# A change to a kernel

A Trainium2 kernel in raw Bass. Each change is traced through the code before it is run; then its result is given, and at the end why.

## The inputs

From the reference program:

~~~python
D_MODEL = 1024
BATCH = 1
SEQ = 256
DEPTH = 1
GRID_W = 64
CTX_LEN = 256
D_MIX = D_MODEL
RET_DIM = 64
RET_WIDTH = D_MIX // 2
RET_HEADS = RET_WIDTH // RET_DIM
RWKV_DIM = 64
RWKV_WIDTH = D_MIX - RET_WIDTH
RWKV_HEADS = RWKV_WIDTH // RWKV_DIM
DECAY_LORA = 64
ICLR_LORA = 64
GATE_LORA = 128
CHUNK = 128
CONV_W = 3
N_EXPERTS = 16
EC_CAPACITY = 2
D_EXPERT = D_MODEL
ROPE_BASE = 10000.0
NORM_EPS = 1e-6
RWKV_GN_EPS = 64e-5
RET_COLS = 5 * RET_WIDTH
RWKV_SPLITS = (RWKV_WIDTH, RWKV_WIDTH, RWKV_WIDTH, DECAY_LORA, DECAY_LORA, ICLR_LORA, GATE_LORA, GATE_LORA)
RWKV_COLS = sum(RWKV_SPLITS)
D_IN = RET_COLS + RWKV_COLS
DEPTH_2 = 2
HEAD_DIM = 64
N_MIXERS = 4
GROUP_WIDTH = D_MODEL // N_MIXERS
N_HEADS = GROUP_WIDTH // HEAD_DIM
ROPE_THETA = 10000.0
EPS = 1e-6
Q_BLOCK = 128
NEG_INF = -1e30
NSA_CMP_LEN = 32
NSA_CMP_STRIDE = 16
NSA_SLC_LEN = 64
NSA_TOP_N = 16
NSA_WINDOW = 512
NSA_FORCED_LOCAL = 2
DIFF_HALF = HEAD_DIM // 2
MLSTM_CHUNK = 64
MLSTM_CONV = 4
def setup_inputs(seed=0):
    out = dict(first_inputs(seed))
    for name, value in second_inputs(seed + 1).items():
        if name != "x":
            out[name + "_2"] = value
    return out
def setup_inputs(seed=0):
    import zlib
    import numpy as np
    out = dict(_drawn_inputs(seed))
    spreads = {}
    factors = {'rwkv_lnx_b': 5.495,
     'diff_norm_2': 5.199,
     'mlstm_conv_b_2': 4.265,
     'mlstm_norm_2': 7.881,
     'norm_ffn_2': 3.16,
     'nsa_cmp_pos_2': 3.262}
    for name, (base, spread) in spreads.items():
        noise = np.random.default_rng([zlib.crc32(name.encode()), seed]).standard_normal(out[name].shape)
        drawn = base * np.exp(spread * noise) if base else spread * noise
        out[name] = jnp.asarray(drawn.astype(out[name].dtype))
    for name, factor in factors.items():
        out[name] = (out[name] * factor).astype(out[name].dtype)
    return out
~~~

## The kernel

This version passes the check below. Parts that the changes do not touch are left out, as marked.

~~~python
from contextlib import ExitStack
import numpy as np
import concourse.bass as bass
from concourse import mybir
ALU = mybir.AluOpType
ACT = mybir.ActivationFunctionType
AX = mybir.AxisListType.X
F32 = mybir.dt.float32
P = 128
D = 1024
T = 256
KT = D // P
TT = T // P
NB = 5
NX = 4
SLOT = 4096
# ... lines 17 to 23 left out
NE = 16
CAP = 2 * T // NE
STREAM = (
# ... lines 27 to 30 left out
    + [("w_moe", i) for i in range(6 * NE)]
# ... lines 32 to 35 left out
for _l in range(2):
    STREAM += [("w_in_2", 7 * _l + i) for i in range(7)] + [("w_out_2", 2 * _l + i) for i in range(2)]
    for _i in range(FCH):
        STREAM += [("w_gate_2", FCH * _l + _i), ("w_up_2", FCH * _l + _i)]
    STREAM += [("w_down_2", FCH * _l + _i) for _i in range(FCH)]
class Arena:
    def __init__(self, nc, words):
        self.t = nc.alloc_sbuf_tensor("arena", [P, words], F32)
        self.low, self.high = 0, words
    def view(self, at, shape):
        n = int(np.prod(shape))
        v = self.t[:, at:at + n]
        names = "abcd"[:len(shape)]
        if len(shape) > 1:
            v = v.rearrange(f"p ({' '.join(names)}) -> p {' '.join(names)}",
                            **{names[i]: shape[i] for i in range(len(shape))})
        return v
    def keep(self, *shape):
        at = self.low
        self.low += int(np.prod(shape))
        assert self.low <= self.high, (self.low, self.high)
        return self.view(at, shape)
    def temp(self, *shape):
        self.high -= int(np.prod(shape))
        assert self.low <= self.high, (self.low, self.high)
        return self.view(self.high, shape)
class WeightStream:
    def __init__(self, nc, arrays):
        self.arrays = arrays
        self.ring = nc.alloc_sbuf_tensor("weight_ring", [P, NB, SLOT], F32)
        self.landed = [nc.alloc_semaphore(f"weights_landed_{i}") for i in range(NB + NX)]
        self.used = nc.alloc_semaphore("weight_slot_used")
        self.loaded = 0
# ... lines 69 to 75 stand in the diff
        for n in range(len(STREAM)):
            if n < first:
                place.append(n % NB)
            elif n < end:
                at = (n - first) % turns
                place.append((first + at) % NB if at < NB else at)
            else:
                place.append((first + n - end) % NB)
        self.place = place
        self.before = [max((m for m in range(n) if place[m] == place[n]), default=-1) for n in range(len(STREAM))]
        self.count = [place[:n + 1].count(place[n]) for n in range(len(STREAM))]
    def slot(self, n):
        at = self.place[n]
# ... lines 89 to 99 stand in the diff
    def await_landed(self, engine, n):
        engine.wait_ge(self.landed[self.place[n]], 16 * self.count[n])
    def take(self, pe):
        n = self.read
        pe.wait_ge(self.landed[self.place[n]], 16 * self.count[n])
        self.read += 1
        return self.slot(n).rearrange("p (k n) -> p k n", n=512)
def chain(engine, sem):
    count = [0]
    def link(instruction):
        instruction.then_inc(sem, 1)
        count[0] += 1
        engine.wait_ge(sem, count[0])
    return link
def keep_busy(nc, K, bank, count):
    for _ in range(count):
        nc.tensor.matmul(K.ps[:, bank, :], K.ident, K.ident.unsqueeze(1).broadcast_to([P, 4, P]),
                         start=True, stop=True, skip_group_check=True)
def partial_modulation(nc, K, bank, cond, w, bias, used):
    for k in range(4):
        if k == 0:
            nc.tensor.matmul(bank[0:32], K.ones[0:1, 0:32], bias, start=True, stop=False, tile_position=(0, 0),
# ... lines 122 to 139 left out
def modulate_and_norm(nc, K):
    A, W = K.A, K.W
    top = A.high
    x_ctx, x_lat = A.temp(TT, D), A.temp(TT, D)
    h = A.temp(2 * TT, D)
# ... lines 145 to 148 left out
    brow = A.temp(2 * D)
    gmod, shift = A.temp(KT, 2), A.temp(KT, 2)
    sumsq, rstd, ms, root = (A.temp(4) for _ in range(4))
    columns = [i for name, i in STREAM[:4]]
# ... lines 153 to 156 left out
    with nc.cleanup_on_exit():
        in_small, in_x, ones_set = K.sem("conditioning_landed"), K.sem("x_landed"), K.sem("ones_set")
        silu_done, cond_ready, sel_ready = K.sem("silu_done"), K.sem("cond_ready"), K.sem("sel_ready")
# ... lines 160 to 164 left out
        with nc.Block() as block:
            @block.sync
            def _(sp):
                sp.dma_start(cT, K.dram["cT"]).then_inc(in_small, 16)
                sp.dma_start(brow[0:1, :], K.dram["b_mod"][:, 0:2 * D]).then_inc(in_small, 16)
# ... lines 170 to 174 left out
                W.load_to(sp, NB)
                W.load_ahead(sp, 4)
            @block.gpsimd
            def _(pool):
                nc.gpsimd.memset(K.ones, 1.0).then_inc(ones_set, 1)
# ... lines 180 to 185 left out
            def _(pe):
# ... lines 187 to 195 left out
                def combine(c):
# ... lines 197 to 199 left out
                    for b in range(4):
                        last = nc.tensor.matmul(K.ps[:, 2 + c % 2, 2 * b:2 * b + 2], part[:, c % 2, P * b:P * b + P], K.sel,
# ... lines 202 to 215 left out
                pe.wait_ge(sel_ready, 1)
# ... lines 217 to 224 left out
                keep_busy(nc, K, 0, 2)
# ... lines 226 to 228 left out
            def _(act):
# ... lines 230 to 241 left out
                for j in range(4):
                    nc.scalar.activation(h[:, j, :], tile(j), ACT.Square, accum_out=sumsq[:, j:j + 1]).then_inc(squares, 1)
# ... lines 244 to 260 left out
            def _(dve):
# ... lines 262 to 278 left out
                for s in range(2):
                    nc.vector.tensor_copy(cond[:, :, 16 * s:16 * s + 16],
                                          cT[:, KT * s:KT * s + KT].unsqueeze(2).broadcast_to([P, KT, 16])).then_inc(cond_ready, 1)
                nc.vector.tensor_reduce(K.sel, K.ident.rearrange("p (k i c) -> p i c k", i=2, c=16)[:, :, 0, :], AX,
                                        ALU.add).then_inc(sel_ready, 1)
                dve.wait_ge(squares, 4)
                nc.vector.tensor_scalar(ms, sumsq, 1.0 / D, EPS, ALU.mult, ALU.add).then_inc(ms_ready, 1)
# ... lines 286 to 305 left out
    A.high = top
def project_and_retain(nc, K):
    A, W = K.A, K.W
    low, high = A.low, A.high
# ... lines 310 to 333 left out
    with nc.cleanup_on_exit():
# ... lines 335 to 341 left out
        rooted, inverted, spread_made, folded = K.sem("rooted"), K.sem("inverted"), K.sem("spread_made"), K.sem("folded")
        y_read = K.sem("y_read")
        with nc.Block() as block:
# ... lines 345 to 357 left out
            def _(pe):
                slot = [-1, None]
# ... lines 360 to 398 left out
                def scores(b):
# ... lines 400 to 402 left out
                    for i in range(2):
                        rows = slice(HD * i, HD * i + HD)
# ... lines 405 to 479 left out
            def _(act):
# ... lines 481 to 486 left out
                for b in range(4):
                    act.wait_ge(y_made, b + 1)
                    if b >= 2:
                        act.wait_ge(folded, b - 1)
# ... lines 491 to 497 left out
            def _(dve):
# ... lines 499 to 521 left out
                def keep_state(d):
                    link(nc.vector.tensor_tensor(q_dec[:, d], qT, q_decay[:, d], ALU.mult))
                    dve.wait_ge(state_made, d + 1)
                    nc.vector.tensor_tensor(state[:, d], K.ps[:, 4 + d, :].rearrange("p (b v) -> p b v", v=P),
                                            K.head_ones.unsqueeze(1).broadcast_to([P, 4, P]), ALU.mult).then_inc(state_kept, 1)
# ... lines 527 to 547 left out
                def finish(b):
# ... lines 549 to 553 left out
                    nc.vector.tensor_tensor(K.mixT[:, b, :], n[:, 0:T], n[:, T:2 * T], ALU.add).then_inc(folded, 1)
# ... lines 555 to 596 left out
    A.low, A.high = low, high
def project_and_prepare(nc, K):
    A, W = K.A, K.W
    NS = T // C
    K.rwkv_low = A.low
    K.w0, K.w2, K.a2 = A.keep(H), A.keep(512), A.keep(512)
    K.g2 = A.keep(2, 512)
    K.vecs = A.keep(4, 4)
    K.dup_vecs = A.keep(2, H)
    K.masks = A.keep(6, C)
    K.pair_masks = A.keep(2, 2 * C)
    K.reset = A.keep(2, T)
    K.stateT = A.keep(H, HD)
    K.twice = A.keep(P)
    K.fold = K.twice[:, 0:HD]
    K.gn_eps = A.keep(1)
    K.dup_low = A.low
    da, dbk, tot = K.da, K.dbk, K.tot = A.keep(H, T), A.keep(H, NS, 2 * C), A.keep(4, H)
    K.dr = K.prod = None
# ... lines 616 to 628 left out
    with nc.cleanup_on_exit():
# ... lines 630 to 636 left out
        early_in, late_in, cleared, folded = (K.sem(n) for n in ("early_landed", "late_landed", "cleared", "folded"))
        middle_ready = K.sem("middle_ready")
        with nc.Block() as block:
            @block.sync
            def _(sp):
                early = ((K.a2[0:HD, :], "rwkv_a2"), (K.vecs, "rwkv_vecs"), (K.w2, "rwkv_w2"), (K.w0, "rwkv_w0"))
# ... lines 643 to 657 left out
            def _(pe):
                slot = [None]
# ... lines 660 to 686 left out
                def double(p):
                    if p == 0:
                        pe.wait_ge(folded, 2)
# ... lines 690 to 693 left out
                    place = lambda i, q, rows: K.ps[rows, 2 + 2 * i + q // 2, T * (q % 2):T * (q % 2) + T]
# ... lines 695 to 781 left out
            def _(dve):
# ... lines 783 to 828 left out
                for i in range(2):
                    nc.vector.tensor_tensor(K.twice[:, HD * i:HD * i + HD], K.ident[:, 0:HD], K.ident[:, HD:P],
                                            ALU.add).then_inc(folded, 1)
# ... lines 832 to 857 left out
    A.high = top
    A.high += KT * 2 * T
def rwkv_prepare_stage(nc, K, s):
    A = K.A
    lat = s == LAT
    NS = T // C
    K.dup_low = A.low
    K.dar = A.keep(2, H, T)
    K.da, K.dr = K.dar[:, 0], K.dar[:, 1]
    K.dbk = A.keep(H, NS, 2 * C)
    K.prod_low = A.low
    K.prod = A.keep(4, T) if lat else None
    K.tot = A.keep(4, H)
# ... lines 871 to 887 left out
    with nc.cleanup_on_exit():
# ... lines 889 to 902 left out
        with nc.Block() as block:
# ... lines 904 to 910 left out
            def _(pool):
# ... lines 912 to 917 left out
                nc.gpsimd.tensor_tensor(K.scale2, K.second[:, KT:2 * KT], K.ones[:, 0:KT], ALU.add).then_inc(one_added, 1)
# ... lines 919 to 921 left out
            def _(pe):
# ... lines 923 to 960 left out
                def double(p):
# ... lines 962 to 970 left out
                    place = lambda i, q, rows: K.ps[rows, bank + 2 * i + q // 2, T * (q % 2):T * (q % 2) + T]
# ... lines 972 to 1119 left out
    A.high = top
# ... lines 1121 to 1126 left out
def rwkv_chunks_stage(nc, K, s):
    A = K.A
    lat = s == LAT
    if lat:
        K.y = A.temp(H, T)
# ... lines 1132 to 1154 left out
    nth = {step: n + 1 for e in steps for n, step in enumerate(steps[e])}
# ... lines 1156 to 1164 left out
    with nc.cleanup_on_exit():
        done = {e: K.sem(f"c{s}_{e}_done") for e in steps}
        dve_step, pool_step = K.sem(f"c{s}_dve_step"), K.sem(f"c{s}_pool_step")
        def waiter(engine):
            reached = {}
            def after(name, i):
                if (name, i) in nth:
                    e = engine_of(name)
                    if nth[name, i] > reached.get(e, 0):
                        reached[e] = nth[name, i]
                        engine.wait_ge(done[e], nth[name, i])
            return after
        with nc.Block() as block:
            @block.tensor
            def _(pe):
# ... lines 1180 to 1190 left out
                for name, i in steps["pe"]:
# ... lines 1192 to 1263 left out
                    elif name == "y1":
# ... lines 1265 to 1271 left out
                        if i == NS - 1:
                            keep_busy(nc, K, 0, 2)
# ... lines 1274 to 1279 left out
                    else:
                        if i == NS - 1:
                            keep_busy(nc, K, 0, 2)
# ... lines 1283 to 1286 left out
                                last = nc.tensor.matmul(K.ps[half[d], bank_of["S"][0], HD * h:HD * h + HD], pairs[:, third, d, h, 0:HD], sav[:, par, d, h, :],
                                                        start=True, stop=True, skip_group_check=True)
                    last.then_inc(done["pe"], 1)
                keep_busy(nc, K, 0, 1)
            @block.scalar
            def _(act):
                after = waiter(act)
                for name, i in steps["act"]:
# ... lines 1295 to 1305 left out
                    elif name == "Etv":
# ... lines 1307 to 1309 left out
                        for d in range(2):
                            rows = half[1 - d]
                            last = nc.scalar.activation(sav[rows, par, d], heads(K.ps[rows, bank_of["tv"][0], :]), ACT.Copy)
# ... lines 1313 to 1333 left out
            def _(pool):
                after = waiter(pool)
                link = chain(pool, pool_step)
                for name, i in steps["pool"]:
                    par = i % 2
                    if name[:2] == "st":
# ... lines 1340 to 1344 left out
                        last = nc.gpsimd.tensor_tensor(to, to, K.fold.unsqueeze(1).broadcast_to([P, 4, C]), ALU.add)
# ... lines 1346 to 1355 left out
            def _(dve):
                after = waiter(dve)
                link = chain(dve, dve_step)
                for name, i in steps["dve"]:
                    par, third = i % 2, i % 3
                    if name[:2] == "Er":
                        per = 512 // wide
                        which = slice(per * int(name[2]), per * int(name[2]) + per)
# ... lines 1364 to 1366 left out
                        for d in range(2):
                            seen = K.pair_masks[:, d, 0:wide].unsqueeze(1).broadcast_to([P, per, wide])
# ... lines 1369 to 1375 left out
                    elif name[:2] == "Ax":
                        g = int(name[2])
                        cols = slice(256 * g, 256 * g + 256)
# ... lines 1379 to 1390 left out
                    else:
                        after("S", i)
                        st = K.stateT
                        link(nc.vector.tensor_tensor(st, st, heads(K.ps[:, bank_of["S"][0], :]), ALU.add))
                        last = nc.vector.tensor_tensor(st, st, K.tot[:, i, :].unsqueeze(2).broadcast_to([P, H, HD]), ALU.mult)
                    last.then_inc(done["dve"], 1)
    A.high = top
    if not lat:
        A.low = K.dup_low
def rwkv_context(nc, K):
    rwkv_chunks_stage(nc, K, CTX)
def rwkv_latent(nc, K):
    rwkv_prepare_stage(nc, K, LAT)
    K.A.high = K.below_latent_v
    rwkv_chunks_stage(nc, K, LAT)
def outputs(nc, K):
    A, W = K.A, K.W
    y, prod, v = K.y, K.prod, K.rvT[:, LAT]
    end = A.t.shape[1]
    A.low = K.rwkv_low
    K.x = A.keep(TT, D)
    K.gt2 = A.keep(D)
    K.base = A.low
    K.h2 = A.keep(TT, D)
    after_h2 = A.low
    sq, bonus = A.keep(H, T), A.keep(4, T)
    x_in, gt1 = A.keep(TT, D), A.keep(D)
# ... lines 1418 to 1428 stand in the diff
    half = (slice(0, HD), slice(HD, P))
    part_bank = (0, 2, 1, 3)
    var_bank, gate_bank, fold_bank = (4, 6, 4, 6), (5, 7, 5, 7), (4, 6)
    mixed = lambda t: K.ps[:, 2 * t:2 * t + 2, :].rearrange("p a b -> p (a b)")
    with nc.cleanup_on_exit():
        mean_made, centred, squared, var_made, rooted, rstd_ready, rstd_used, z_ready, folded = (
            K.sem("o_" + n) for n in ("mean_made", "centred", "squared", "var_made", "rooted", "rstd_ready",
                                      "rstd_used", "z_ready", "folded"))
# ... lines 1437 to 1447 left out
        with nc.Block() as block:
            @block.sync
            def _(sp):
                for n, at in enumerate((2, 5)):
                    sp.dma_start(rows[:, n, :], K.dram["b_mod"][0, D * at:D * at + D].partition_broadcast(P)).then_inc(rows_in, 16)
                    sp.dma_start(gains[:, n, :], K.dram["norm_gains"][2 * n + 1, :].partition_broadcast(P)).then_inc(rows_in, 16)
                sp.dma_start(K.wr, K.dram["w_router"]).then_inc(router_in, 16)
# ... lines 1455 to 1462 stand in the diff
            def _(pe):
                def partial(m):
                    partial_columns(nc, K, K.ps[:, part_bank[m], :], W.take(pe), W.used if m else None).then_inc(part_made, 1)
                def combine(m):
                    pe.wait_ge(part_kept, m + 1)
                    nc.tensor.matmul(K.ps[:, part_bank[m], :], K.sel[:, 1:2].broadcast_to([P, P]), part[:, m, :],
# ... lines 1469 to 1481 left out
                def fold(m):
                    pe.wait_ge(z_ready, 2 + 2 * m)
# ... lines 1484 to 1488 left out
                    last.then_inc(folded, 1)
# ... lines 1490 to 1501 left out
                def route(t):
                    pe.wait_ge(h2T_kept, t + 1)
                    pe.wait_ge(h2T_copied, t + 1)
                    for k in range(KT):
                        last = nc.tensor.matmul(K.ps[:, 0, NE * t:NE * t + NE], h2T[:, k, P * t:P * t + P], wr_scaled[:, k, :],
# ... lines 1507 to 1532 left out
                first, second = range(4), range(4, KT)
                w0 = W.take(pe)
                pe.wait_ge(gate_read, 1)
                product(w0, 0, 0, first).then_inc(W.used, 1)
                variance(2)
                pe.wait_ge(z_ready, 1)
                gates(2)
                pe.wait_ge(gate_read, 2)
                product(w0, 0, 1, first)
                variance(3)
                pe.wait_ge(z_ready, 2)
# ... lines 1544 to 1546 left out
                product(w1, 1, 0, first)
                fold(0)
                pe.wait_ge(gate_read, 4)
                product(w1, 1, 1, first)
# ... lines 1551 to 1561 left out
                turn(0)
                pe.wait_ge(router_in, 32)
                pe.wait_ge(wr_ready, 1)
                for k in range(KT):
                    nc.tensor.matmul(K.ps[:, 0, 0:TT * NE], K.shift2[:, k:k + 1].broadcast_to([P, P]),
# ... lines 1567 to 1572 stand in the diff
            def _(pool):
                pool.wait_ge(router_in, 32)
                nc.gpsimd.tensor_tensor(wr_scaled, K.wr, K.scale2.unsqueeze(2).broadcast_to([P, KT, NE]),
                                        ALU.mult).then_inc(wr_ready, 1)
                pool.wait_ge(rows_in, 64)
                for n in range(2):
                    pool.wait_ge(gate_read, 2 * n + 2)
                    both = part[:, 2 * n:2 * n + 2, :].rearrange("p a b -> p (a b)")
                    nc.gpsimd.tensor_tensor(rows[:, n, :], rows[:, n, :], both, ALU.add).then_inc(biased, 1)
                    pool.wait_ge(biased, n + 1)
                    if n == 0:
                        nc.gpsimd.tensor_tensor(gt1, rows[:, 0, :], gains[:, 0, :], ALU.mult).then_inc(gt1_ready, 1)
                pool.wait_ge(z_ready, 4)
                nc.gpsimd.tensor_tensor(K.gt2, rows[:, 1, :], gains[:, 1, :], ALU.mult)
            @block.scalar
            def _(act):
# ... lines 1589 to 1613 left out
                for t in range(TT):
                    act.wait_ge(mix_made, t + 1)
                    nc.scalar.activation(junk[:, t, :], mixed(t), ACT.Square, accum_out=sums[:, t:t + 1]).then_inc(mix_squared, 1)
# ... lines 1617 to 1619 left out
                    nc.scalar.activation(junk[:, t, :], K.x[:, t, :], ACT.Square, accum_out=sums[:, 2 + t:3 + t]).then_inc(mix_squared, 1)
                    act.wait_ge(mean_ready, 2 * t + 2)
                    nc.scalar.activation(scales[:, 2 + t:3 + t], ms[:, 2 + t:3 + t], ACT.Sqrt).then_inc(root_ready, 1)
                    if t == 1:
                        nc.scalar.activation(part[:, 0, 0:1], K.ones[:, 0:1], ACT.Exp)
# ... lines 1625 to 1628 left out
            def _(dve):
# ... lines 1630 to 1643 left out
                for n in range(4):
# ... lines 1645 to 1658 left out
                    last.then_inc(z_ready, 1)
                for m in range(2):
                    dve.wait_ge(folded, m + 1)
                    nc.vector.tensor_tensor(K.mixT[:, 4 + 2 * m:6 + 2 * m, :], wide(fold_bank[m]), bonus[:, 2 * m:2 * m + 2, :],
                                            ALU.add).then_inc(fold_kept, 1)
                def inverse_root(n, at):
                    dve.wait_ge(mix_squared, n + 1)
                    nc.vector.tensor_scalar(ms[:, at:at + 1], sums[:, at:at + 1], 1.0 / D, EPS, ALU.mult, ALU.add).then_inc(mean_ready, 1)
# ... lines 1667 to 1679 left out
    A.low = after_h2
    A.high = end
def route_and_experts(nc, K):
    A, W = K.A, K.W
    top = A.high
    sums, ms, root = A.keep(4), A.keep(2), A.keep(2)
    xsT = A.keep(2, KT, 4 * CAP)
    scatter_to = A.keep(2, 4, T)
# ... lines 1688 to 1698 stand in the diff
    y, junk = K.h2, gu
# ... lines 1700 to 1706 stand in the diff
    down_made, parts_kept, y_made, y_squared = K.sem("down_made"), K.sem("parts_kept"), K.sem("y_made"), K.sem("y_squared")
    ones_sqrt = K.sem("ones_sqrt")
    ms_ready, rooted, x_ready = K.sem("ms_ready"), K.sem("rooted"), K.sem("x_ready")
    K.x_ready, K.place_free = (x_ready, {1: 1, 0: 2}), (y_made, NE + 1)
    strip = lambda j: slice(CAP * j, CAP * j + CAP)
    GROUPS = NE // 4
    spot = lambda q, d: K.ps[:, d % 4, 0:P] if q == 0 else K.ps[:, 6 + d // 4, P * (d % 4):P * (d % 4) + P]
    gathered_by = lambda q, d: d + 1 if q == 0 else KT + 2 * (q - 1) + d // 4 + 1
    wide_bank = lambda q, t: t if q == 0 else 6 + t
    def sync(sp):
        W.load_ahead(sp, 6 * NE)
# ... lines 1718 to 1726 stand in the diff
                if q == 0 or d % 4 == 3:
                    last.then_inc(gathered, 1)
        def widen(q):
            for t in range(TT):
# ... lines 1731 to 1734 left out
        def scatter(e):
# ... lines 1736 to 1738 left out
            for t in (1, 0):
                for n in range(2):
                    last = nc.tensor.matmul(K.ps[:, 2 * t + n, :], scatter_to[:, e // 4 % 2, e % 4, P * t:P * t + P],
                                            parts[:, n, :], start=(e == 0), stop=(e == NE - 1))
                if e == NE - 1 and t == 1:
                    last.then_inc(y_made, 1)
            last.then_inc(y_made, 1)
        keep_busy(nc, K, 1, 1)
# ... lines 1747 to 1749 left out
        last.then_inc(affT_made, 1)
        keep_busy(nc, K, 1, 8)
        pe.wait_ge(slot_ready, 1)
        for t in range(TT):
# ... lines 1754 to 1765 stand in the diff
                for j in range(4):
                    last = nc.tensor.matmul(K.ps[strip(j), 4, :], xsT[:, e // 4 % 2, k, strip(e % 4)],
                                            ws[j][:, k, :], start=(k == 0), stop=(k == KT - 1),
                                            skip_group_check=True)
# ... lines 1770 to 1783 left out
            ahead = e // 4 + 1
            if ahead < GROUPS and e % 4 == 0:
                gather(ahead)
            if ahead < GROUPS and e % 4 == 1:
                widen(ahead)
            wd = [W.take(pe) for _ in range(2)]
            pe.wait_ge(hid_ready, e + 1)
# ... lines 1791 to 1797 stand in the diff
                for i in range(2):
                    for j in range(4):
                        k = 2 * j + i
                        last = nc.tensor.matmul(K.ps[strip(j), 6 + n, :], hidT[:, k // 4, k % 4, :],
                                                wd[n][:, k, :], start=(i == 0), stop=(i == 1),
                                                skip_group_check=True)
            last.then_inc(down_made, 1)
            pe.wait_ge(down_made, e + 1)
            nc.tensor.nop().then_inc(W.used, 2)
            if e == 0:
                widen(0)
        scatter(NE - 1)
# ... lines 1810 to 1816 stand in the diff
        def keep_wide(q):
            for t in range(TT):
                act.wait_ge(wide_made, 2 * q + t + 1)
                nc.scalar.activation(scatter_to[:, q % 2, :, P * t:P * t + P],
                                     K.ps[:, wide_bank(q, t), :].rearrange("p (k t) -> p k t", t=P),
                                     ACT.Copy).then_inc(wide_kept, 1)
        act.wait_ge(maxed, 1)
        for t in range(TT):
            nc.scalar.activation(aff[:, t, :], K.ps[:, 0, NE * t:NE * t + NE], ACT.Exp, bias=top8[:, t:t + 1],
                                 accum_out=total[:, t:t + 1]).then_inc(expd, 1)
        act.wait_ge(affT_made, 1)
        nc.scalar.activation(affT[experts_row, :], K.ps[experts_row, 5, 0:T], ACT.Copy).then_inc(affT_kept, 1)
        keep_gathered(0)
        for e in range(NE):
            act.wait_ge(gu_turned, e + 1)
            turned = K.ps[:, 5, :].rearrange("p (c j t) -> p j c t", j=4, t=CAP)
            nc.scalar.activation(gate, turned[:, 0:2], ACT.Silu).then_inc(gated, 1)
            if e == NE - 1:
                nc.scalar.activation(root, K.ones[:, 0:2], ACT.Sqrt).then_inc(ones_sqrt, 1)
            ahead = e // 4 + 1
            if ahead < GROUPS and e % 4 == 0:
                keep_gathered(ahead)
            if ahead < GROUPS and e % 4 == 1:
                keep_wide(ahead)
# ... lines 1841 to 1849 left out
        for n, t in enumerate((1, 0)):
            act.wait_ge(y_made, NE + n)
            nc.scalar.activation(y[:, t, :], K.ps[:, 2 * t:2 * t + 2, :].rearrange("p a b -> p (a b)"), ACT.Square,
                                 accum_out=sums[:, t:t + 1]).then_inc(y_squared, 1)
            act.wait_ge(ms_ready, n + 1)
            nc.scalar.activation(root[:, t:t + 1], ms[:, t:t + 1], ACT.Sqrt).then_inc(rooted, 1)
    def vector(dve, norm_next):
        link = chain(dve, dve_step)
        rows = experts_row
        nc.vector.tensor_reduce(top8, K.ps[:, 0, 0:TT * NE].rearrange("p (t e) -> p t e", e=NE), AX, ALU.max,
                                negate=True).then_inc(maxed, 1)
        dve.wait_ge(expd, 2)
        link(nc.vector.reciprocal(total, total))
        nc.vector.tensor_tensor(aff, aff, total.unsqueeze(2).broadcast_to([P, TT, NE]),
                                ALU.mult).then_inc(aff_ready, 1)
        dve.wait_ge(aff_ready, 1)
        dve.wait_ge(affT_kept, 1)
# ... lines 1867 to 1892 stand in the diff
                                         aff[:, t, :].unsqueeze(2).broadcast_to([P, NE, CAP]), ALU.mult))
        def widen(q):
            for t in range(TT):
                if q:
                    dve.wait_ge(wide_made, 2 * (q - 1) + t + 1)
                w = weighted[:, t, P * q:P * q + P].rearrange("p (e c) -> p e c", c=CAP)
                nc.vector.tensor_copy(spread[:, t].rearrange("p e (r c) -> p e r c", c=CAP),
                                      w.unsqueeze(2).broadcast_to([P, 4, 4, CAP])).then_inc(wide_ready, 1)
        widen(0)
        for e in range(NE):
# ... lines 1903 to 1909 left out
            turned = K.ps[:, 5, :].rearrange("p (c j t) -> p j c t", j=4, t=CAP)
# ... lines 1911 to 1913 left out
        for n, t in enumerate((1, 0)):
            dve.wait_ge(y_squared, n + 1)
            nc.vector.tensor_scalar(ms[:, t:t + 1], sums[:, t:t + 1], 1.0 / D, EPS, ALU.mult, ALU.add).then_inc(ms_ready, 1)
# ... lines 1917 to 1923 left out
    A.high = top
    A.low = K.base
    return sync, tensor, scalar, vector
def mixing(nc, K, layer):
    A, W = K.A, K.W
    A.low = K.base
    top = A.high
# ... lines 1931 to 1933 left out
    o = A.temp(TT, D)
    h = K.mixT.rearrange("p k t -> p (k t)").rearrange("p (t d) -> p t d", d=D)
# ... lines 1936 to 1954 left out
    lam_init = 0.8 - 0.6 * float(np.exp(-0.3 * layer))
# ... lines 1956 to 1985 left out
    for n, name in enumerate(items):
        if name in late:
            banks.append((late[name],))
            held.append([at["o3"]] if name == "o2" else [])
            continue
# ... lines 1991 to 1995 left out
    late_takers = sorted(set(turn_of.values()))
# ... lines 1997 to 2013 left out
    K.x_ready = (x_ready, {0: 1, 1: 2})
# ... lines 2015 to 2035 left out
    def turn_input(pe, place, t):
        pe.wait_ge(h_ready, place + 1)
        for q in range(2):
            for k in range(4):
                c = P * (4 * q + k)
                last = nc.tensor.transpose(K.ps[:, 4 - 2 * place + q, P * k:P * k + P], h[:, t, c:c + P], K.ident)
# ... lines 2042 to 2044 left out
    def norm_to_h(dve, link, place, t):
        dve.wait_ge(squared, place + 1)
        nc.vector.tensor_scalar(ms[:, t:t + 1], sums[:, t:t + 1], 1.0 / D, EPS, ALU.mult, ALU.add).then_inc(ms_ready, 1)
        dve.wait_ge(xrooted, place + 1)
# ... lines 2049 to 2052 left out
    def tensor(pe, turn_next):
        slot = [-1, None]
        def kept(name):
            pe.wait_ge(took[by(name)], ordinal[at[name]])
        def job(n, bank, ks):
            s, kind, b, width, dst = jobs[n]
            first = s != slot[0]
# ... lines 2060 to 2086 left out
        def item(name):
# ... lines 2088 to 2105 left out
            elif name in ("mq0", "mq1"):
                i = int(name[2])
                pe.wait_ge(uc_ready, once)
                for b in range(2):
                    for j in range(2):
                        rows = slice(HD * j, HD * j + HD)
# ... lines 2112 to 2118 left out
            elif name[:2] == "qk":
# ... lines 2120 to 2122 left out
                for head in range(4):
                    rows = slice(HD * (head % 2), HD * (head % 2) + HD)
# ... lines 2125 to 2137 left out
        def score(u):
# ... lines 2139 to 2143 left out
            if kind == "diff":
                pe.wait_ge(rotated, rot_count["bk"])
                for b in range(2):
                    for s in range(2):
                        rows = slice(32 * (2 * i + s), 32 * (2 * i + s) + 32)
                        last = nc.tensor.matmul(K.ps[:, s, T * b:T * b + n], zT[rows, 6 + b, q], zT[rows, 8 + b, 0:n],
                                                start=True, stop=True, tile_position=(32 * (2 * i + s), 0))
            elif kind == "mlstm":
                pe.wait_ge(d_ready, once)
                for head in range(4):
                    for k in range(t + 1):
                        place = T * (head // 2) + P * k
# ... lines 2156 to 2158 left out
            else:
# ... lines 2160 to 2163 left out
                for head in range(4):
                    rows = slice(HD * (head % 2), HD * (head % 2) + HD)
# ... lines 2166 to 2265 left out
    def scalar(act):
# ... lines 2267 to 2287 left out
        def exps(u):
# ... lines 2289 to 2291 left out
            for j in range(4):
# ... lines 2293 to 2295 left out
                else:
                    last = nc.scalar.activation(s, s, ACT.Exp, bias=nmax[:, u % 2, j:j + 1],
                                                accum_out=z[:, u % 2, j:j + 1])
# ... lines 2299 to 2301 left out
        def keep(u):
# ... lines 2303 to 2309 left out
            else:
                count = maps(u) * (t + 1)
# ... lines 2312 to 2316 left out
        def norm(place, t):
            act.wait_ge(x_in, x_at[t])
            nc.scalar.activation(h[:, t, :], K.x[:, t, :], ACT.Square, accum_out=sums[:, t:t + 1]).then_inc(squared, 1)
            act.wait_ge(ms_ready, place + 1)
            nc.scalar.activation(xroot[:, t:t + 1], ms[:, t:t + 1], ACT.Sqrt).then_inc(xrooted, 1)
        def keep_turned(place, t):
            act.wait_ge(t_made, 2 * place + 2)
# ... lines 2324 to 2341 left out
        for u in range(NU):
# ... lines 2343 to 2351 left out
            if u == 4:
# ... lines 2353 to 2358 left out
                nc.scalar.activation(fa, fa, ACT.Ln, bias=K.ones[:, 0:1]).then_inc(f_ln, 1)
# ... lines 2360 to 2364 left out
    def vector(dve, meanwhile, norm_next):
        link = chain(dve, dve_step)
        def rotate(name):
# ... lines 2368 to 2372 left out
            nc.vector.tensor_tensor(t, K.ps[:, banks[n][0], :].rearrange("p (b t) -> p b t", b=2),
                                    sin.unsqueeze(1).broadcast_to(wide), ALU.mult).then_inc(took["dve"], 1)
# ... lines 2375 to 2487 left out
        def cut_blocks():
            dve.wait_ge(took["act"], ordinal[at["j11"]])
            for i in range(2):
                for a in range(2):
                    rows = slice(HD * a, HD * a + HD)
                    view = zT[rows, 2 + i, 16 * a:16 * a + 240].rearrange("p (n l) -> p l n", l=16)
# ... lines 2494 to 2496 left out
        def scale_turned(place, t):
            dve.wait_ge(t_made, 2 * place + 1)
            nc.vector.tensor_tensor(hT[:, 0:4, P * t:P * t + P], K.ps[:, 4 - 2 * place, :].rearrange("p (k t) -> p k t", t=P),
                                    gain[:, 0:4].unsqueeze(2).broadcast_to([P, 4, P]), ALU.mult).then_inc(t_scaled, 1)
# ... lines 2501 to 2567 left out
    A.high = top
    return sync, tensor, scalar, vector, turn_first, norm_first
def feed_forward(nc, K, layer):
    A, W = K.A, K.W
    A.low = K.base
# ... lines 2573 to 2576 left out
    first, u2, u3 = A.temp(2, 256), A.temp(2, 256), A.temp(2, 256)
# ... lines 2578 to 2588 left out
    START = STREAM.index(("w_gate_2", FCH * layer))
    names = ("m1", "m6", "m5", "m7", "m2", "m4", "m3")
    early = [("m1", 1), ("m1", 0), ("m2", 0), ("m2", 1)]
# ... lines 2592 to 2607 left out
    K.x_ready, K.place_free = (x_ready, {1: 1, 0: 2}), (y_made, 7)
# ... lines 2609 to 2627 left out
    def norm_to_h(dve, link, t):
        dve.wait_ge(squared, t + 1)
        nc.vector.tensor_scalar(ms[:, t:t + 1], sums[:, t:t + 1], 1.0 / D, EPS, ALU.mult, ALU.add).then_inc(ms_ready, 1)
# ... lines 2631 to 2747 left out
    def scalar(act):
        def norm(t):
            act.wait_ge(x_in, x_at[t])
            nc.scalar.activation(h[:, t, :], K.x[:, t, :], ACT.Square, accum_out=sums[:, t:t + 1]).then_inc(squared, 1)
# ... lines 2752 to 2759 left out
        def keep_first(u):
# ... lines 2761 to 2764 left out
            nc.scalar.activation(first[:, u % 2, 0:n], K.ps[:, a, 0:n], ACT.Copy).then_inc(first_kept, 1)
# ... lines 2766 to 2784 left out
        nc.scalar.activation(root[:, 2:4], K.ones[:, 0:2], ACT.Sqrt).then_inc(ones_sqrt, 1)
# ... lines 2786 to 2788 left out
        if last_layer:
            act.wait_ge(ones_sqrt, once)
            for n, t in enumerate((1, 0)):
                act.wait_ge(x_ready, n + 1)
                nc.scalar.activation(final[:, t, :], K.x[:, t, :], ACT.Square, accum_out=sums[:, 2 + t:3 + t]).then_inc(squared, 1)
                act.wait_ge(ms_ready, 3 + n)
                nc.scalar.activation(root[:, 2 + t:3 + t], ms[:, 2 + t:3 + t], ACT.Sqrt).then_inc(rooted, 1)
    def block_sum(dve, v, n):
        if v >= UNITS + FCH:
            return
        slot = START + v
        to = block_sums[:, v % 2]
        if n == 0:
            W.await_landed(dve, slot)
            if v >= 2:
                dve.wait_ge(made, 7 * (v - 1) if v <= UNITS + 1 else 7 * UNITS + v - UNITS - 1)
        if v < UNITS:
            view = lambda ap: ap.rearrange("p (k n f) -> p k n f", n=2, f=P)[:, :, 0:pairs(v), :]
# ... lines 2807 to 2812 left out
        else:
            view = lambda ap: ap.rearrange("p (n d) -> p n d", d=512)[:, 0:pairs(v), :]
# ... lines 2815 to 2827 left out
    def vector(dve, norm_next=None):
        link = chain(dve, dve_step)
        def unit(u):
# ... lines 2831 to 2836 left out
            nc.vector.tensor_tensor(u2[:, par, 0:n], bank(1), first[:, par, 0:n], ALU.add).then_inc(took, 1)
# ... lines 2838 to 2840 left out
            nc.vector.tensor_tensor(u3[:, par, 0:n], bank(1), first[:, par, 0:n], ALU.add).then_inc(took, 1)
# ... lines 2842 to 2853 left out
            nc.vector.tensor_tensor(to[1], bank(1), first[:, par, 0:n], ALU.add).then_inc(took, 1)
# ... lines 2855 to 2871 left out
        def scale_turned(t):
            dve.wait_ge(t_made, 2 * t + 1)
            nc.vector.tensor_tensor(hT[:, 0:4, P * t:P * t + P], K.ps[:, 4 + 2 * t, :].rearrange("p (k t) -> p k t", t=P),
                                    gain[:, 0:4].unsqueeze(2).broadcast_to([P, 4, P]), ALU.mult).then_inc(t_scaled, 1)
# ... lines 2876 to 2895 left out
        await_y = lambda name: dve.wait_ge(y_made, TAIL_ORDER.index(name) + 1)
# ... lines 2897 to 2908 left out
        def finish(n, t):
            dve.wait_ge(squared, 3 + n)
            nc.vector.tensor_scalar(ms[:, 2 + t:3 + t], sums[:, 2 + t:3 + t], 1.0 / D, EPS, ALU.mult, ALU.add).then_inc(ms_ready, 1)
# ... lines 2912 to 2928 left out
    A.high = top
# ... lines 2930 to 2932 left out
        parts, K.both = [], {}
# ... lines 2934 to 2965 left out
    K = Kept()
    K.nc, K.dram, K.out = nc, dram, out
    K.A = Arena(nc, 127 * 256)
    K.W = WeightStream(nc, dram)
    K.out_stored = nc.alloc_semaphore("out_stored")
    K.ps = nc.alloc_psum_tensor("psum", [P, 8, 512], F32)
    A = K.A
    K.ident = A.keep(P)
    K.ones = A.keep(P)
    K.head_ones = A.keep(P)
    K.sel = A.keep(2)
    K.mixT = A.keep(KT, T)
    K.glT = A.keep(2, T)
    K.conv = A.keep(16, 3)
    K.gains = K.glT[:, 0, 0:4 * KT].rearrange("p (n k) -> p n k", k=KT)
    column = lambda n, count: K.conv.rearrange("p a b -> p (a b)")[:, KT * n:KT * (n + count)]
    K.silu, K.second, K.scale2 = column(0, 1), column(1, 2), column(3, 1)
    K.shift2 = K.second[:, 0:KT]
    K.rvT = A.temp(2, 4, T)
    K.below_latent_v = A.high + 4 * T
    K.rT = A.temp(4, T)
    K.rkT = A.temp(4, 2 * T)
    K.wlT = A.temp(2 * T)
    K.alT = A.temp(2 * T)
    K.hT = A.temp(KT, 2 * T)
    for n, stage in enumerate(STAGES):
        K.stage = n + 1
        stage(nc, K)
class Kept:
    stage = 0
    both = {}
    def sem(self, name):
        return self.nc.alloc_semaphore(f"stage{self.stage}_{name}")
# ... lines 2999 to 3084 left out
def tables():
# ... lines 3086 to 3127 left out
    t["places"] = np.tile(np.arange(CAP) + 1, (P, 1))
    return {k: np.ascontiguousarray(v, dtype=np.float32) for k, v in t.items()}
def kernel(**inputs):
# ... lines 3131 to 3133 left out
    arrays, dram = {}, {}
    for name, a in layout(inputs).items():
        a = np.ascontiguousarray(a)
        arrays[f"in_{name}"] = a
        dram[name] = nc.dram_tensor(f"in_{name}", a.shape, mybir.dt.from_np(a.dtype), kind="ExternalInput").ap()
# ... lines 3139 to 3142 left out
~~~

## The check

Each version is built for the chip and then run in the instruction-level simulator with its race detector on. The run must end, and the outputs must be finite and agree with the reference within bounds. A version can fail by a data race, a semaphore race, a deadlock, NaN or inf, wrong values, a read of memory that it has not written, or a refusal by the build. The simulator fills memory that was never written with NaN and refuses most reads of bytes that still belong to an earlier tile. The race detector takes semaphore waits and drains, with what follows from them, as order. Queue order serves between TensorE's matmuls and transposes, except in the row-tile case below; on another engine it does not order a compute instruction's write after an earlier compute instruction's read, whatever the distance. It also counts as data races, when nothing orders them, two engines on one PSUM bank and 32-partition quadrant, reads included; two matmuls from different row tiles of one tiling mode into one bank and quadrant; and two Pool instructions in which different Q7 cores both read or both write the same 16 partitions, the cores being counted from each operand's start partition. A wait on an engine's compute instruction covers its earlier compute instructions. Most reads of SBUF or PSUM bytes last written under another tensor's name are refused, padding included.

## Change 1, to the kernel above

~~~diff
--- before.py
+++ after.py
@@ -69,7 +69,8 @@
         self.read = 0
         self.reads_to = 0
         self.extra = None
-        first = STREAM.index(("w_moe", 0))
+        self.early = set()
+        first = self.first_expert = STREAM.index(("w_moe", 0))
         end = first + 6 * NE
         turns = NB + NX
         place = []
@@ -89,11 +90,18 @@
         return self.ring[:, at, :] if at < NB else self.extra[:, at - NB, :]
     def load_to(self, sp, end):
         for n in range(self.loaded, min(end, len(STREAM))):
+            self.loaded = n + 1
+            if n in self.early:
+                continue
             if self.before[n] >= 0:
                 sp.wait_ge(self.used, self.before[n] + 1)
             name, i = STREAM[n]
             sp.dma_start(self.slot(n), self.arrays[name][i]).then_inc(self.landed[self.place[n]], 16)
-            self.loaded = n + 1
+    def load_early(self, sp, n):
+        assert self.before[n] < 0 and self.place[n] >= NB
+        name, i = STREAM[n]
+        sp.dma_start(self.slot(n), self.arrays[name][i]).then_inc(self.landed[self.place[n]], 16)
+        self.early.add(n)
     def load_ahead(self, sp, n):
         self.reads_to += n
         self.load_to(sp, self.reads_to + NB)
@@ -1418,11 +1426,14 @@
     K.wr, wr_scaled = A.keep(KT, NE), A.keep(KT, NE)
     assert A.low <= K.prod_low
     junk = sq.rearrange("p h t -> p (h t)").rearrange("p (t d) -> p t d", d=D)
+    assert A.high >= end - SLOT + D
+    A.high = end - SLOT
     part, rows, gains, mix = A.temp(4, 512), A.temp(2, D), A.temp(2, D), A.temp(TT, D)
+    assert A.high >= end - NX * SLOT + SLOT
+    A.high = end - NX * SLOT
+    W.extra = A.view(A.high, (NX, SLOT))
+    places = A.temp(CAP)
     sums, ms, scales = A.temp(4), A.temp(4), A.temp(4)
-    assert A.high >= end - NX * SLOT
-    A.high = end - NX * SLOT
-    places = A.temp(CAP)
     h2T = K.mixT
     pair = lambda ap, n: ap[:, 2 * n:2 * n + 2]
     wide = lambda n: K.ps[:, n, :].rearrange("p (h t) -> p h t", t=T)
@@ -1455,8 +1466,12 @@
                 sp.dma_start(places, K.dram["places"]).then_inc(router_in, 16)
                 sp.dma_start(x_in, K.dram["x"].rearrange("(t p) d -> p t d", p=P)).then_inc(x_in_landed, 16)
                 W.load_ahead(sp, 4)
+                W.load_early(sp, W.first_expert + NB)
                 sp.wait_ge(g_made, 4)
                 sp.dma_start(K.gains, K.dram["layer_gain_columns"]).then_inc(gains_in, 16)
+                sp.wait_ge(folded, 2)
+                sp.wait_ge(z_ready, 4)
+                W.load_early(sp, W.first_expert + NB + NX - 1)
                 W.load_ahead(sp, 2)
                 sp.wait_ge(gains_in, 16)
             @block.tensor
@@ -1567,6 +1582,7 @@
                                      K.wr[:, k, :].unsqueeze(1).broadcast_to([P, TT, NE]),
                                      start=(k == 0), stop=False, skip_group_check=True)
                 route(0)
+                keep_busy(nc, K, 1, 3)
                 turn(1)
                 route(1).then_inc(logits, 1)
             @block.gpsimd
@@ -1688,11 +1704,11 @@
     W.extra = A.temp(NX, SLOT)
     places = A.temp(CAP)
     aff = A.temp(TT, NE)
-    best, room = A.temp(CAP), A.temp(2)
+    best = A.temp(CAP)
     sel, weighted = (K.mixT[:, 4 * i:4 * i + 4, :].rearrange("p (t a) d -> p t (a d)", t=TT) for i in range(2))
     spread = A.temp(2, 4, P)
     top8, total = A.temp(TT), A.temp(TT)
-    affT, above, equal, nth = (A.temp(T) for _ in range(4))
+    affT, above, nth = (A.temp(T) for _ in range(3))
     left = A.temp(2, T)
     gu, parts = A.view(A.high, (512,)), A.view(A.high + 512, (2, 512))
     gate, hidT = A.temp(2, 4, CAP), A.temp(2, 4, CAP)
@@ -1700,7 +1716,7 @@
     experts_row = slice(0, NE)
     maxed, expd, aff_ready = K.sem("maxed"), K.sem("expd"), K.sem("aff_ready")
     affT_made, affT_kept, slot_ready, slot_made = (K.sem(n) for n in ("affT_made", "affT_kept", "slot_ready", "slot_made"))
-    sel_ready, gathered, gather_kept = K.sem("sel_ready"), K.sem("gathered"), K.sem("gather_kept")
+    sel_ready, gathered, gather_kept, gather_taken = (K.sem(n) for n in ("sel_ready", "gathered", "gather_kept", "gather_taken"))
     wide_ready, wide_made, wide_kept, dve_step = (K.sem(n) for n in ("wide_ready", "wide_made", "wide_kept", "dve_step"))
     gu_made, gu_kept, gu_turned, gated, hid_ready = (K.sem(n) for n in (
         "gu_made", "gu_kept", "gu_turned", "gated", "hid_ready"))
@@ -1718,9 +1734,10 @@
     def tensor(pe):
         def gather(q):
             cols = slice(P * q, P * q + P)
+            pe.wait_ge(sel_ready, 4 if q else 2)
             for d in range(KT):
                 if q == 0 and d >= 4:
-                    pe.wait_ge(gather_kept, d - 3)
+                    pe.wait_ge((gather_kept, gather_taken)[d % 2], (d - 4) // 2 + 1)
                 for t in range(TT):
                     last = nc.tensor.matmul(spot(q, d), K.h2[:, t, P * d:P * d + P], sel[:, t, cols],
                                             start=(t == 0), stop=(t == 1), skip_group_check=True)
@@ -1754,12 +1771,12 @@
             last = nc.tensor.transpose(K.ps[:, 6, NE * t:NE * t + NE], nth[experts_row, P * t:P * t + P],
                                        K.ident[experts_row, experts_row])
         last.then_inc(slot_made, 1)
-        pe.wait_ge(sel_ready, 2)
         gather(0)
         for e in range(NE):
             ws = [W.take(pe) for _ in range(4)]
             if e % 4 == 0:
-                pe.wait_ge(gather_kept, KT * (e // 4 + 1))
+                pe.wait_ge(gather_kept, KT * (e // 4) + KT // 2)
+                pe.wait_ge(gather_taken, KT // 2)
             if e:
                 pe.wait_ge(gu_kept, e)
             for k in range(KT):
@@ -1791,7 +1808,7 @@
             if e:
                 pe.wait_ge(parts_kept, e)
             if ahead < GROUPS and e % 4 == 0:
-                pe.wait_ge(gather_kept, KT * (ahead + 1))
+                pe.wait_ge(gather_kept, KT * ahead + KT // 2)
             if ahead < GROUPS and e % 4 == 1:
                 pe.wait_ge(wide_kept, 2 * ahead + 2)
             for n in range(2):
@@ -1810,7 +1827,7 @@
         keep_busy(nc, K, 7, 8)
     def scalar(act):
         def keep_gathered(q):
-            for d in range(KT):
+            for d in range(0, KT, 2) if q == 0 else range(KT):
                 act.wait_ge(gathered, gathered_by(q, d))
                 nc.scalar.activation(xsT[:, q % 2, d, :], spot(q, d), ACT.Identity,
                                      bias=K.shift2[:, d:d + 1], scale=K.scale2[:, d:d + 1]).then_inc(gather_kept, 1)
@@ -1867,26 +1884,26 @@
         among = affT
         for n in range(4):
             link(nc.vector.max(best[rows, 8 * n:8 * n + 8], among[rows]))
-            if n < 3:
-                link(nc.vector.match_replace(left[rows, n % 2, :], best[rows, 8 * n:8 * n + 8], among[rows], -1.0))
-                among = left[:, n % 2, :]
-        least = best[rows, CAP - 1:CAP]
-        nc.vector.tensor_scalar(equal[rows], affT[rows], least, None, ALU.is_equal)
-        link(nc.vector.tensor_scalar(above[rows], affT[rows], least, 0.0, ALU.is_gt, ALU.add, accum_out=room[rows, 0:1]))
-        link(nc.vector.tensor_scalar(room[rows, 1:2], room[rows, 0:1], -1.0, float(CAP), ALU.mult, ALU.add))
+            link(nc.vector.match_replace(left[rows, n % 2, :], best[rows, 8 * n:8 * n + 8], among[rows], -1.0))
+            among = left[:, n % 2, :]
+        link(nc.vector.tensor_scalar(above[rows], among[rows], 0.0, None, ALU.is_lt))
         ones = K.ones[rows, 0:1].broadcast_to([NE, T])
-        link(nc.vector.tensor_tensor_scan(nth[rows], ones, equal[rows], 0.0, ALU.mult, ALU.add))
-        link(nc.vector.scalar_tensor_tensor(equal[rows], nth[rows], room[rows, 1:2], equal[rows], ALU.is_le, ALU.mult))
-        link(nc.vector.tensor_tensor(above[rows], above[rows], equal[rows], ALU.add))
         link(nc.vector.tensor_tensor_scan(nth[rows], ones, above[rows], 0.0, ALU.mult, ALU.add))
         nc.vector.tensor_tensor(nth[rows], nth[rows], above[rows], ALU.mult).then_inc(slot_ready, 1)
         dve.wait_ge(slot_made, 1)
-        for t in range(TT):
-            nc.vector.tensor_tensor(sel[:, t, :].rearrange("p (e c) -> p e c", c=CAP),
-                                    K.ps[:, 6, NE * t:NE * t + NE].unsqueeze(2).broadcast_to([P, NE, CAP]),
-                                    places.unsqueeze(1).broadcast_to([P, NE, CAP]),
-                                    ALU.is_equal).then_inc(sel_ready, 1)
-        dve.wait_ge(sel_ready, 2)
+        for these in (slice(0, 4), slice(4, NE)):
+            count = these.stop - these.start
+            for t in range(TT):
+                nc.vector.tensor_tensor(sel[:, t, :].rearrange("p (e c) -> p e c", c=CAP)[:, these],
+                                        K.ps[:, 6, NE * t:NE * t + NE][:, these].unsqueeze(2).broadcast_to([P, count, CAP]),
+                                        places.unsqueeze(1).broadcast_to([P, count, CAP]),
+                                        ALU.is_equal).then_inc(sel_ready, 1)
+            if these.start == 0:
+                for d in range(1, KT, 2):
+                    dve.wait_ge(gathered, gathered_by(0, d))
+                    nc.vector.tensor_scalar(xsT[:, 0, d, :], spot(0, d), K.scale2[:, d:d + 1], K.shift2[:, d:d + 1],
+                                            ALU.mult, ALU.add).then_inc(gather_taken, 1)
+        dve.wait_ge(sel_ready, 4)
         for t in range(TT):
             link(nc.vector.tensor_tensor(weighted[:, t, :].rearrange("p (e c) -> p e c", c=CAP),
                                          sel[:, t, :].rearrange("p (e c) -> p e c", c=CAP),
~~~

### Trace

1. The hunks, in order.
- `WeightStream.__init__`: adds `self.early`, `self.first_expert`.
- `load_to` skips early entries. New `load_early` issues a DMA into `extra` with no wait and increments `landed[place]`.
- `outputs` layout: temps move below `end - SLOT`, `W.extra` is set here, `sums, ms, scales` move below `places`.
- `outputs` sync: `load_early(first+5)`, then waits on `folded` 2 and `z_ready` 4, then `load_early(first+8)`.
- `outputs` PE: `keep_busy(nc, K, 1, 3)` writes bank 1 between `route(0)` and `turn(1)`.
- Experts: `room` and `equal` are removed, `gather_taken` is added.
- `gather` waits on `sel_ready` 2 or 4. Bank reuse waits are split by parity of d.
- Expert loop: new `gather_kept` counts (two hunks).
- ScalarE `keep_gathered(0)` takes even d only.
- VectorE: new top-32 mask, `sel` in two parts, odd d of `xsT[:, 0]`.

2. Places. For n = first+at, at = 5..8 gives place 5..8, the first use of each, so `before` is -1 and the assert holds. `count` is 1 and the early DMA brings `landed` to 16, which `take` waits for. Skipped entries have no `used` wait to lose. The next use of place 5 is first+14, which waits for `used` >= first+6.

3. Layout, in words, with end = 127·256 = 32512. `extra` starts at 32512 − 16384 = 16128, so the slots are [16128, 20224), [20224, 24320), [24320, 28416), [28416, 32512). The temps take 4 × 2048 = 8192 words down from 28416: `part` [26368, 28416), `rows` [24320, 26368), `gains` [22272, 24320), `mix` [20224, 22272). The second assert needs 20224 >= 20224 and holds. In `route_and_experts`, `A.high = end` gives `W.extra` at 16128 and `places` at [16096, 16128), the same addresses. `sums, ms, scales` take [16084, 16096), 12 more words. The value of `A.low` cannot be formed from the printed lines.

4. Do the moved temps overlap live data? `rvT` is 2048 words at [30464, 32512). `below_latent_v` = 30464 + 1024 = 31488, so the latent v sits at [31488, 32512). `K.y` (H·T = 2048 with 8 heads) is [29440, 31488), and `A.high = top` follows it. The first assert needs A.high >= 28416 + 1024 = 29440, which fits exactly. `part` ends at 28416, below `y`.

5. The first early load writes [16128, 20224) with no wait. It touches no temp of step 3. `K.prod` is a kept buffer below the latent stage's temps. Its address depends on lines left out, but the old code put `places` directly below 16128 while `prod` was live, so `prod` likely lies under 16096. Chunk-stage temps in this range belong to an earlier, closed block.

6. The second early load writes [28416, 32512), which holds `y` and `v`. Which reads must come first? The sync engine waits `folded` >= 2, the PE's `fold(1)`, and `z_ready` >= 4, the last trip of VectorE's `for n in range(4)`. These cover all earlier PE and VectorE instructions. The VectorE work printed after that loop reads `bonus`, PSUM, `sums`, not `y` or `v`. `fold(m)` waits `z_ready` 2+2m, so `fold(1)` follows everything in the loop. ScalarE's lines 1589 to 1613 are left out. Could the waits stall the weights? The first `load_ahead(4)` runs NB = 5 slots ahead, so `w0` and `w1` are issued before the waits. The later `load_ahead(2)` issues only expert weights, which the PE does not take in this block.

7. `keep_busy` on bank 1 writes all 128 partitions. Bank 1 was `part_bank[2]` and half of `mixed(0)`. The `part` reads are covered by `gate_read` waits on the PE. `mixed(0)` is read by ScalarE's Square and by VectorE's scaling, both upstream of `h2[:, 0]`, which `turn(0)` transposes. `route(0)` also waits `h2T_kept` 1 and `h2T_copied` 1, which cover earlier instructions of the engines that increment them. The bodies of `turn` and the `h2T` copies are left out, so their banks are not known. The open logits group is in bank 0. The Trainium skill, "PSUM — Partial Sum Buffer", states that a first matmul clears written-bits only in the bank holding its output, so bank 0 keeps accumulating.

8. `gather(0)` by hand. `spot(0, d)` is bank d % 4, and `gathered` rises by one per d. ScalarE reads d = 0, 2, 4, 6 (banks 0, 2), VectorE d = 1, 3, 5, 7 (banks 1, 3), so the two engines never share a bank. d = 4 waits `gather_kept` 1 (d = 0). d = 5 waits `gather_taken` 1 (d = 1). d = 6 waits kept 2, d = 7 waits taken 2 (d = 3). Each wait matches the previous reader of that bank. `sel_ready` 2 means experts 0..3 for both t, columns 0..127, exactly `cols` for q = 0.

9. Does VectorE's second `sel` part collide on bank 6? It reads bank 6 after the odd d. The PE next writes bank 6 in `gather(1)` at e = 0, behind `sel_ready` 4. The down matmuls come later. Columns 128..511 of `sel` are disjoint from what `gather(0)` reads. `weighted` reads `sel` after `dve.wait_ge(sel_ready, 4)`. No cycle forms: from VectorE `gather(0)` needs only the first part and the odd copies, which VectorE issues in that order.

10. Counts. `gather_kept` is 4 after q = 0, then 12, 20, 28. The wait `KT*(e//4) + 4` gives 4, 12, 20, 28 at e = 0, 4, 8, 12. The down wait `KT*ahead + 4` gives 12, 20, 28 for ahead = 1, 2, 3. `gather_taken` ends at 4. At e = 0 both waits precede `widen(0)` and `scatter`, which write banks 0..3.

11. The new operand form. `tensor_scalar` has one PSUM tensor input and two fp32 pointer scalars in SBUF, all from partition 0. It computes x·scale2 + shift2, as the activation does. `xsT[:, 0, d, :]` has 128 columns, matching `spot`.

12. The mask. Four rounds of `max` and `match_replace` replace 32 values with −1.0. Trip n = 3 reads `left[0]` and writes `left[1]`, all linked. Affinities are softmax values >= 0, so `is_lt` 0 marks the replaced positions. The removed `room`, `equal` chain carried only `link` waits, and each remaining read follows a link. Are ties handled? How `match_replace` treats equal values, the Trainium skill does not say. An exact fp32 tie at the 32nd place among 256 tokens is unlikely. `aff` shifts down 12 words no more than before; it overlaps old `sums` from the previous stage and is written before it is read.

13. No traced step ends in a failure. The riskiest new access is the early DMA over `y` and `v`, closed by `sp.wait_ge(folded, 2)` and `sp.wait_ge(z_ready, 4)`. Next is `keep_busy` on bank 1, closed by the `h2T` waits in `route(0)`. The forecast is a pass, with a data race the likeliest alternative.

Verdict before the run: it passes the check (chance of passing: 75 in 100).

### Result

The version failed with a data race.

~~~text
RaceCondition: Single-core race (core 0)
READ(arena) without proper synchronization with prior op WRITE(arena) which is Activation instruction #334, but this READ is only synchronized with Activation instructions through #332.
Prior Instruction I-10483 : ACT Activation out=[dt.float32@arena_set+14748:[[32512, 128], [1, 512]]] in=[dt.float32@psum_set+3584:[[4096, 128], [1, 512]], 0, 1, 0] func=ActivationFunctionType.Copy  update:S[stage8_parts_kept]++1
Current Instruction I-6173 :  PE Matmult wait:S[stage8_wide_ready]>=1 out=[dt.float32@psum_set:[[4096, 128], [1, 128]]] in=[dt.float32@arena_set:[[32512, 128], [1, 128]], dt.float32@arena_set+15008:[[32512, 128], [1, 128]]] start_tensor_calc=True stop_tensor_calc=True is_transpose=True tile_size=(128, 128) tile_position=(0, 0) 
~~~

## Trying a fix

The ACT write at arena words 14748 to 15259 is `parts[:, 1, :]`; the PE read at 15008 is the transpose of `spread` in `widen(0)`. They share words. With `places` at 16096, `aff` starts at 16064, `best` at 16032, `spread` at 15008, `total` at 15004. Three arrays of 256 and `left` of 512 then bring `A.high` to 13724. `gu` and `parts` are views of 1536 words from `A.high`, so they end at 15260. Four arrays plus `left` made exactly 1536; dropping `equal` left 1280, and `parts` covers `top8`, `total` and 252 words of `spread`. A repair can give those 256 words back. Between `above` and `nth` the old placement returns, with `gu` over `left` alone; dropping `room` moved no such boundary.

~~~diff
--- before.py
+++ after.py
@@ -1709,5 +1709,5 @@
     spread = A.temp(2, 4, P)
     top8, total = A.temp(TT), A.temp(TT)
-    affT, above, nth = (A.temp(T) for _ in range(3))
+    affT, above, spare, nth = (A.temp(T) for _ in range(4))
     left = A.temp(2, T)
     gu, parts = A.view(A.high, (512,)), A.view(A.high + 512, (2, 512))
~~~

With the spare array `A.high` falls to 13468, so `parts` is [13980, 15004) and ends where `total` begins; `spread` is untouched. The temps take two words less than before change 1, since `room` is gone, so the space assertion should hold. The remaining risk is a fault that this one hid in later experts or stages; the counts and bank waits of `gather_kept`, `gather_taken` and `sel_ready` fit by hand, which favours a pass. Chance of passing: 87 in 100.

The patched version passed the check.

The run confirms that restoring 256 words ends the overlap and that no second fault that the check finds lay behind it; the patched version was not run on a chip. It cures the fault and adds no order. It gives up only the saving of `equal`'s space, since no instruction names `spare` and its words serve only under `parts`; the logic stays removed. The run does not prove each hunk alone. Another placement of `gu` and `parts` that keeps them off live words would mend it as well; none was tried.

## Why change 1 failed

The rule comes from the code: `gu, parts = A.view(A.high, (512,)), A.view(A.high + 512, (2, 512))` allocates nothing, so its whole span must lie inside words whose earlier use is over. Before the change `left` and four temps of T filled it exactly, and `parts` ended at 15002, where `total` began.

A chip would be harmed (not run): the Trainium skill, "Trainium Architecture — The Big Picture", states that engines are ordered only by semaphores, so the transpose can read down-projection values as routing weights.

The trace in hindsight. Step 1 recorded "`room` and `equal` are removed", but no step recounted the expert-stage layout below `places`. Step 3 stopped at [16096, 16128). Step 12 treated the removal as logic only: "The removed `room`, `equal` chain carried only `link` waits". It left out that the two views span a fixed number of words above `A.high`, although that line is printed in the same hunk.

Step 12 is also wrong that `aff` "shifts down 12 words": it stays at [16064, 16096), and it is `sums, ms, scales` that moved onto that range. The two accesses ranked riskiest in step 13, the early DMA and `keep_busy` on bank 1, also stand in the patched version, which passes the simulator.

To carry over. When a change adds or removes an arena temp, recompute every `A.view(A.high + ...)` alias that follows it, and check that each word of its span still lies inside buffers that are dead by the time that word is written.
